# A change to a kernel

A Trainium2 kernel in raw Bass. Each change is traced through the code before it is run; then its result is given, and at the end why.

## The inputs

From the reference program:

~~~python
D_MODEL = 2048
BATCH = 1
SEQ = 256
DEPTH = 1
CHUNK = 64
Q_BLOCK = 128
D_MIX = D_MODEL
M_HEADS = 4
M_DV = D_MIX // 2 // M_HEADS
M_DQK = M_DV // 2
M_QK = 2 * M_HEADS * M_DQK
CONV_W = 4
A_HEADS = 4
A_DV = D_MIX // 2 // A_HEADS
A_DQK = A_DV // 2
D_FF = -(-8 * D_MODEL // (3 * 256)) * 256
RMS_EPS = 1e-6
NEG = -1e30
IN_SIZES = (M_QK, M_HEADS * M_DV, M_HEADS * M_DV, M_HEADS, M_HEADS,
            A_HEADS * 2 * A_DQK, A_HEADS * 2 * A_DQK, A_HEADS * A_DV)
N_IN = sum(IN_SIZES)
kernel_name = 'hymba_mlstm_diffattn_block'
_drawn_inputs = setup_inputs
def setup_inputs(seed: int = 0) -> dict:
    key = jax.random.key(seed)
    ks = jax.random.split(key, 20)
    f32 = jnp.float32
    def nrm(k, shape, scale):
        return jax.random.normal(k, shape, f32) * scale
    return {
        'x': nrm(ks[0], (BATCH, SEQ, D_MODEL), 1.0),
        'norm1_w': 1.0 + nrm(ks[1], (DEPTH, D_MODEL), 0.02),
        'w_in': nrm(ks[2], (DEPTH, D_MODEL, N_IN), D_MODEL ** -0.5),
        'conv_w': nrm(ks[3], (DEPTH, CONV_W, M_QK), CONV_W ** -0.5),
        'conv_b': nrm(ks[4], (DEPTH, M_QK), 0.02),
        'i_bias': nrm(ks[5], (DEPTH, M_HEADS), 0.1),
        'f_bias': jnp.linspace(3.0, 6.0, M_HEADS, dtype=f32)[None, :] + nrm(ks[6], (DEPTH, M_HEADS), 0.1),
        'm_norm_w': 1.0 + nrm(ks[7], (DEPTH, M_HEADS, M_DV), 0.02),
        'q_norm_w': 1.0 + nrm(ks[8], (DEPTH, A_DQK), 0.02),
        'k_norm_w': 1.0 + nrm(ks[9], (DEPTH, A_DQK), 0.02),
        'lambda_q1': nrm(ks[10], (DEPTH, A_DQK), 0.1),
        'lambda_k1': nrm(ks[11], (DEPTH, A_DQK), 0.1),
        'lambda_q2': nrm(ks[12], (DEPTH, A_DQK), 0.1),
        'lambda_k2': nrm(ks[13], (DEPTH, A_DQK), 0.1),
        'a_norm_w': 1.0 + nrm(ks[14], (DEPTH, A_HEADS, A_DV), 0.02),
        'w_out': nrm(ks[15], (DEPTH, D_MIX, D_MODEL), D_MIX ** -0.5),
        'norm2_w': 1.0 + nrm(ks[16], (DEPTH, D_MODEL), 0.02),
        'w_gate': nrm(ks[17], (DEPTH, D_MODEL, D_FF), D_MODEL ** -0.5),
        'w_up': nrm(ks[18], (DEPTH, D_MODEL, D_FF), D_MODEL ** -0.5),
        'w_down': nrm(ks[19], (DEPTH, D_FF, D_MODEL), D_FF ** -0.5),
    }
def setup_inputs(seed=0):
    import zlib
    import numpy as np
    out = dict(_drawn_inputs(seed))
    spreads = {}
    factors = {'conv_b': 8.0,
     'i_bias': 8.0,
     'm_norm_w': 8.0,
     'q_norm_w': 4.743,
     'k_norm_w': 4.469,
     'a_norm_w': 5.546,
     'norm2_w': 4.558}
    for name, (base, spread) in spreads.items():
        noise = np.random.default_rng([zlib.crc32(name.encode()), seed]).standard_normal(out[name].shape)
        drawn = base * np.exp(spread * noise) if base else spread * noise
        out[name] = __import__('jax').numpy.asarray(drawn.astype(out[name].dtype))
    for name, factor in factors.items():
        out[name] = (out[name] * factor).astype(out[name].dtype)
    return out
~~~

## The kernel

This version passes the check below. Parts that the changes do not touch are left out, as marked.

~~~python
import math
from contextlib import ExitStack
import numpy as np
import concourse.bass as bass
from concourse import mybir
F32 = mybir.dt.float32
F32R = mybir.dt.float32r
ALU = mybir.AluOpType
ACT = mybir.ActivationFunctionType
AX = mybir.AxisListType
P = 128
SEQ = 256
TT = SEQ // P
D = 2048
KT = D // P
D_FF = 5632
KF = D_FF // P
NG = 512
CH = 2 * NG
HEADS = 4
DQK = 128
DV = 256
CONV_W = 4
EPS = 1e-6
NEG = -1e30
LAM_INIT = 0.8 - 0.6 * math.exp(-0.3 * 0)
SCALE = DQK ** -0.5
RAW = 4
SPLIT = 4
C_MQK, C_MV, C_MO, C_IF = 0, 1024, 2048, 3072
C_AQ, C_AK, C_AV = 3080, 4104, 5128
G_AQ, G_AK, G_AV, G_MQ, G_MK, G_MV, G_MO = 0, 2, 4, 6, 7, 8, 10
IN_COLS = [C_AQ + NG * g for g in range(6)] + [NG * g for g in range(6)]
GC = KT // 2
IN_CHUNKS = len(IN_COLS) * GC
OUT0 = IN_CHUNKS
OUT_GROUPS = D // NG
FF0 = OUT0 + OUT_GROUPS * GC
FF_SLICES = D_FF // NG
FF_CHUNKS = 2 * GC
DOWN0 = FF0 + FF_SLICES * FF_CHUNKS
DOWN_CHUNKS = KF
R_N1, R_N2, R_MN, R_AN, R_CW, R_CB, R_QN, R_KN, R_LAM = 0, 16, 32, 40, 48, 80, 88, 89, 90
N_PAR = 94
AT_PAR, AT_GATES, AT_ROWS, AT_COLS = 5, 14, 18, 28
AT_SCORE = [39 + 5 * h for h in range(HEADS)]
AT_PT = [p + 4 for p in AT_SCORE]
AT_PV = [p + 5 for p in AT_SCORE]
AT_Y = [p + 7 for p in AT_SCORE]
AT_CONV = [GC * (G_MQ + 1) + 6, GC * (G_MK + 1) + 6]
AT_MS = [73 + 4 * h for h in range(HEADS)]
AT_MPV = [p + 3 for p in AT_MS]
AT_MY = [93, 99]
LAG = 3
def hybrid_block_kernel(nc, x, norm1_w, w_in, conv_w, conv_b, i_bias, f_bias, m_norm_w, q_norm_w,
                        k_norm_w, lambda_q1, lambda_k1, lambda_q2, lambda_k2, a_norm_w, w_out,
                        norm2_w, w_gate, w_up, w_down, out):
    ctx = ExitStack()
    with ctx:
        def sb(name, shape, dt=F32, stack=ctx, parts=P):
            return stack.enter_context(nc.sbuf_tensor(name, [parts] + shape, dt))
        def sem(name):
            return ctx.enter_context(nc.semaphore(name))
# ... lines 64 to 71 left out
        gated = sb("gated", [TT, NG])
        ident = sb("ident", [P])
        par = sb("par", [N_PAR])
        small = sb("small", [168])
        ss_x = small[:, 0:8].rearrange("p (t b) -> p t b", t=TT)
# ... lines 77 to 123 left out
        par_rows = sb("par_rows", [P], F32, mix, R_N2)
# ... lines 125 to 158 left out
        acc = [ctx.enter_context(nc.psum_tensor(f"acc{i}", [P, NG], F32)) for i in range(4)]
        aux = [ctx.enter_context(nc.psum_tensor(f"aux{i}", [P, NG], F32)) for i in range(4)]
# ... lines 161 to 172 left out
        par_turned = sem("par_turned")
        par_ready = sem("par_ready")
# ... lines 175 to 178 left out
        x_squared = sem("x_squared")
# ... lines 180 to 244 left out
        def tiles(w):
            return w[0].rearrange("(k p) n -> p k n", p=P)
# ... lines 247 to 251 left out
        def _(sp):
            def load(n, src, slot, wait=True):
                if wait:
                    sp.wait_ge(lo_done, n - (RAW - 1))
                dst = w_raw[:, slot, :].rearrange("p (k n) -> p k n", k=src.shape[1])
                sp.dma_start(dst, src).then_inc(raw_landed[slot], 16)
            for g, col in enumerate(IN_COLS):
                for c in range(GC):
# ... lines 260 to 282 left out
        def _(pool):
            pool.memset(ident[:], 0.0).then_inc(zeroed, 1)
            pool.memset(causal[:], 0.0).then_inc(zeroed, 1)
            pool.memset(chunk_mask[:], 0.0).then_inc(zeroed, 1)
# ... lines 287 to 306 left out
            for src, r in rows:
                n = src.shape[0] // P
                pool.dma_start(par_rows2[r - R_N2:r - R_N2 + n, :],
                               src.rearrange("(r c) -> r c", c=P)).then_inc(par2_landed, 16)
            pool.dma_start(w_if[:], win_t[:, :, C_IF:C_IF + 8]).then_inc(wif_landed, 16)
            pool.dma_start(bias_if[:, 0:1], i_bias[0].rearrange("(h o) -> h o", o=1)).then_inc(bias_landed, 16)
            pool.dma_start(bias_if[:, 1:2], f_bias[0].rearrange("(h o) -> h o", o=1)).then_inc(bias_landed, 16)
        CONSTS = 9
        @block.tensor
        def _(pe):
            def chunk(n, slot, banks, kts, width, hi, lo, first, last, by_bank=False):
# ... lines 318 to 331 left out
                if not by_bank:
                    mm.then_inc(chunk_used, 1)
            def turn(src, banks, done):
                for t in range(TT):
                    for b in range(4):
                        mm = pe.transpose(banks[t][:, P * b:P * (b + 1)], src[:, t, P * b:P * (b + 1)], ident[:])
                mm.then_inc(done, 1)
            def turn_x(b):
                pe.wait_ge(x_landed[b], 16)
                if b >= 2:
                    pe.wait_ge(turn_lo, 2 * (b - 1))
                turn(res[:, :, NG * b:NG * (b + 1)], aux[2 * (b % 2):2 * (b % 2) + 2], turned)
            def gates():
                pe.wait_ge(wif_lo, 1)
                pe.wait_ge(turn_lo, 8)
                for t in range(TT):
                    o = aux[2][:, 16 * t:16 * t + 16]
                    for k in range(KT):
                        a, b = act_hi[:, k, P * t:P * (t + 1)], act_lo[:, k, P * t:P * (t + 1)]
                        pe.matmul(o, a, w_if_parts[:, k, :], start=(k == 0), stop=False)
                        pe.matmul(o[:, 0:8], b, w_if_parts[:, k, 0:8], start=False, stop=(k == KT - 1))
                pe.matmul(aux[2][:, 32:34], ones[:], lam_prod, start=True, stop=True).then_inc(gates_done, 1)
            def gate_rows():
                pe.wait_ge(gates_read, 1)
                for j in range(2):
                    for t in range(TT):
                        mm = pe.transpose(aux[3][0:HEADS, SEQ * j + P * t:SEQ * j + P * (t + 1)],
                                          gate_cols[:, t, HEADS * j:HEADS * (j + 1)], ident[:])
                mm.then_inc(rows_turned, 1)
            def gate_columns():
                pe.wait_ge(rows_ready, 1)
                pe.wait_ge(lam_read, 1)
                for j, row in enumerate((a_row, neg_m)):
                    for t in range(TT):
                        o = 8 * j + 4 * t
                        mm = pe.transpose(aux[2][:, o:o + 4], row[:, P * t:P * (t + 1)], ident[0:4, 0:4])
                mm.then_inc(cols_turned, 1)
            def scores(h):
                if h == 0:
                    pe.wait_ge(qk_out, 8)
                else:
                    pe.wait_ge(exped, h)
                for c in range(2):
                    b = 2 * h + c
                    pe.matmul(aux[1][:, P * c:P * (c + 1)], aq[:, b, 0:P], ak[:, b, 0:P], start=True, stop=True)
                    mm = pe.matmul(aux[0][:, SEQ * c:SEQ * (c + 1)], aq[:, b, P:SEQ], ak[:, b, :],
                                   start=True, stop=True)
                mm.then_inc(scored, 1)
            def turn_mat(h):
                pe.wait_ge(mat_ready, h + 1)
                if h:
                    pe.wait_ge(mat_out, h)
                for b in range(3):
                    mm = pe.transpose(aux[2][:, P * b:P * (b + 1)], a_mat[:, P * b:P * (b + 1)], ident[:])
                mm.then_inc(mat_turned, 1)
            def attend(h):
                pe.wait_ge(mat_out, h + 1)
                pe.wait_ge(av_ready, 2 * (h // 2 + 1))
                if h:
                    pe.wait_ge(y_mul, h)
                v = slice(DV * h, DV * (h + 1))
                pe.matmul(aux[3][:, 0:DV], a_turn[:, 0:P], av[:, 0, v], start=True, stop=True)
                pe.matmul(aux[3][:, DV:2 * DV], a_turn[:, P:2 * P], av[:, 0, v], start=True, stop=False)
                pe.matmul(aux[3][:, DV:2 * DV], a_turn[:, 2 * P:3 * P], av[:, 1, v],
                          start=False, stop=True).then_inc(pv_done, 1)
            def turn_y(h):
                pe.wait_ge(y_scaled, h + 1)
                for b in range(2):
                    for t in range(TT):
                        mm = pe.transpose(aux[3][:, SEQ * b + P * t:SEQ * b + P * (t + 1)],
                                          stage[:, t, P * b:P * (b + 1)], ident[:])
                mm.then_inc(y_turned, 1)
            def turn_mqk(j):
                pe.wait_ge(stage_ready, 10 + 2 * j)
                if j == 0:
                    pe.wait_ge(exped, HEADS)
                else:
                    pe.wait_ge(conv_done, j)
                for b in range(HEADS):
                    for t in range(TT):
                        o = SEQ * (b % 2) + P * t
                        mm = pe.transpose(aux[b // 2][:, o:o + P], stage[:, t, P * b:P * (b + 1)], ident[:])
                mm.then_inc(m_turned, 1)
            def lstm_scores(h):
                if h == 0:
                    pe.wait_ge(silu_done, 2)
                else:
                    pe.wait_ge(mw_ready, h)
                pe.matmul(aux[0][:, 0:SEQ], mk[:, h, 0:P], mq[:, h, :], start=True, stop=True)
                pe.matmul(aux[0][:, SEQ:SEQ + P], mk[:, h, P:SEQ], mq[:, h, P:SEQ], start=True, stop=True)
                pe.matmul(aux[1][:, 0:SEQ], select[:, h, :], neg_run[:], start=True,
                          stop=True).then_inc(m_scored, 1)
            def lstm_attend(h):
                pe.wait_ge(mw_ready, h + 1)
                pe.wait_ge(mv_ready, 2 * (h // 2 + 1))
                if h == 0:
                    pe.wait_ge(y_mul, HEADS)
                else:
                    pe.wait_ge(mnum_read, 2 * h)
                    pe.wait_ge(msq_done, h)
                pe.matmul(aux[2][:, 0:DV + 1], m_w[:, 0:P], mv[:, 0, h, :], start=True, stop=True)
                pe.matmul(aux[3][:, 0:DV + 1], m_w[:, P:2 * P], mv[:, 0, h, :], start=True, stop=False)
                pe.matmul(aux[3][:, 0:DV + 1], m_w[:, 2 * P:3 * P], mv[:, 1, h, :], start=False,
                          stop=True).then_inc(mpv_done, 1)
            pe.wait_ge(const_ready, CONSTS)
            pe.wait_ge(par_landed, 16)
            pe.transpose(aux[3][:, 0:R_N2], par_rows[:], ident[0:R_N2, 0:R_N2]).then_inc(par_turned, 1)
            turn_x(0)
            pe.wait_ge(par_ready, 1)
            turn_x(1)
            for n in range(IN_CHUNKS):
                g, c = n // GC, n % GC
                if c == 0 and g >= 2:
                    pe.wait_ge(acc_free, g - 1)
                if g == 0 and c % 2 == 0:
                    pe.wait_ge(turn_lo, c + 2)
                banks = acc[2 * (g % 2):2 * (g % 2) + 2]
                chunk(n, n % SPLIT, [[b] for b in banks], (2 * c, 2 * c + 1), 1, act_hi, act_lo,
                      c == 0, c == GC - 1)
                if n in (0, 2):
                    turn_x(2 + n // 2)
                if n == AT_PAR:
                    pe.wait_ge(par2_landed, 16 * 11)
                    pe.wait_ge(turn_lo, 6)
                    pe.transpose(aux[0][:, 0:N_PAR - R_N2], par_rows2[:],
                                 ident[0:N_PAR - R_N2, 0:N_PAR - R_N2]).then_inc(par_turned, 1)
                if n == AT_GATES:
                    gates()
# ... lines 460 to 463 left out
                if 1 <= g <= 4 and c == LAG:
# ... lines 465 to 467 left out
                    else:
                        pe.wait_ge(par_ready, 2)
                    turn(stage, aux[0:2], qk_turned)
                for h in range(HEADS):
                    if n == AT_SCORE[h]:
                        scores(h)
                    if n == AT_PT[h]:
                        turn_mat(h)
                    if n == AT_PV[h]:
                        attend(h)
                    if n == AT_Y[h]:
                        turn_y(h)
                    if n == AT_MS[h]:
                        lstm_scores(h)
                    if n == AT_MPV[h]:
                        lstm_attend(h)
                if g in (G_MQ + 1, G_MK + 1) and c == LAG:
                    turn_mqk(g - G_MQ - 1)
                if n == AT_MY[0]:
                    pe.wait_ge(stage_ready, 14)
                    turn(stage, aux[0:2], turned)
            for n in range(OUT0, FF0):
                g, c = divmod(n - OUT0, GC)
                if c == 0:
                    if g < 2:
                        pe.wait_ge(acc_free, len(IN_COLS) - 1 + g)
                    else:
                        pe.wait_ge(x1_ready, 2 * (g - 1))
# ... lines 496 to 533 left out
            def turn_hidden(i):
                pe.wait_ge(hid_ready, i * 2)
                if isinstance(i, int):
                    pe.wait_ge(hid_lo_done, i * 2 - 2)
                else:
                    pe.wait_ge(hid_lo_done, i * 2 - 2 + 2 * 0)
                turn(stage, aux[0:2], hid_turned)
# ... lines 541 to 544 left out
            for p in range(2):
                first_banks = [[acc[0], aux[2]], [acc[1], aux[3]]]
                last_banks = [[acc[2], aux[0]], [acc[3], aux[1]]]
                for k in range(KF):
                    if p == 0 and k == 0:
# ... lines 550 to 559 left out
        def _(act):
            steps = [0]
            def then(ins):
                steps[0] += 1
                ins.then_inc(act_step, 1)
                act.wait_ge(act_step, steps[0])
            def split_hi(n, slot):
                use = (n - slot) // RAW + 1 if isinstance(n, int) else None
                if use is not None:
                    act.wait_ge(raw_landed[slot], 16 * use)
                else:
                    raise NotImplementedError
                if n >= SPLIT:
                    act.wait_ge(chunk_used, n - (SPLIT - 1))
                act.activation(w_hi[:, slot, :], w_raw[:, slot, :], ACT.Copy).then_inc(hi_done, 1)
            def turned_hi(dst, j, wait, t):
                act.wait_ge(scaled_ready, j)
                act.activation(dst, scaled[:, t, :].rearrange("p (k s) -> p k s", k=4),
                               ACT.Copy).then_inc(turn_hi, 1)
            act.dma_start(par_rows[R_N1:R_N1 + KT, :], norm1_w[0].rearrange("(r c) -> r c", c=P)).then_inc(par_landed, 16)
            def x_hi(b):
                for t in range(TT):
                    turned_hi(act_hi[:, 4 * b:4 * b + 4, P * t:P * (t + 1)], 2 * b + t + 1, None, t)
                for t in range(TT):
                    act.activation(gated[:, t, :], res[:, t, NG * b:NG * (b + 1)], ACT.Square,
                                   accum_out=ss_x[:, t, b:b + 1]).then_inc(x_squared, 1)
            def par_copy(j):
                act.wait_ge(par_turned, j + 1)
                cols, src = [(slice(0, R_N2), aux[3]), (slice(R_N2, N_PAR), aux[0])][j]
                act.activation(par[:, cols], src[:, 0:cols.stop - cols.start], ACT.Copy).then_inc(par_ready, 1)
            def small_work(n):
                g, c = n // GC, n % GC
                if n in (1, 3, 5):
                    x_hi((n + 1) // 2)
                if n == 6:
                    act.wait_ge(x_tot, 1)
                    act.wait_ge(const_ready, CONSTS)
                    act.activation(root, tot, ACT.Sqrt, bias=eps, scale=1.0 / D).then_inc(x_root, 1)
                if n == 8:
                    par_copy(1)
                if n == 8:
                    act.wait_ge(wif_landed, 16)
                    act.activation(w_if_parts[:, :, 0:8], w_if[:], ACT.Copy).then_inc(wif_hi, 1)
                if 1 <= g <= 4 and c == LAG - 1:
                    act.wait_ge(chunk_used, g * GC)
                    banks = acc[2 * ((g - 1) % 2):2 * ((g - 1) % 2) + 2]
                    for t in range(TT):
                        act.activation(gated[:, t, :], banks[t][:], ACT.Square).then_inc(squared, 1)
                if 1 <= g <= 4 and c == LAG:
                    act.wait_ge(qk_var, g)
# ... lines 610 to 618 left out
                if 5 <= g <= 10 and c == LAG - 1:
                    act.wait_ge(chunk_used, g * GC)
                    banks = acc[2 * ((g - 1) % 2):2 * ((g - 1) % 2) + 2]
                    for t in range(TT):
                        if g - 1 < G_MQ:
                            o = NG * (g - 1 - G_AV)
                            dst, src, done = av[:, t, o:o + NG], banks[t][:], av_ready
                        elif g - 1 < G_MV:
                            dst, src, done = stage[:, t, :], banks[t][:], stage_ready
                            act.wait_ge(y_turned, 3 if g - 1 == G_MQ else 4)
                        else:
                            o = 2 * (g - 1 - G_MV)
                            dst = mv[:, t, o:o + 2, 0:DV]
                            src, done = banks[t][:].rearrange("p (h d) -> p h d", h=2), mv_ready
                        act.activation(dst, src, ACT.Copy, scale=r1[:, t:t + 1]).then_inc(done, 1)
                if n == AT_GATES + LAG:
                    act.wait_ge(gates_read, 1)
                    act.activation(lam_exp, aux[2][:, 32:34], ACT.Exp).then_inc(lam_exped, 1)
                if n == AT_ROWS + LAG:
                    act.wait_ge(f_ready, 1)
                    then(act.activation(f_exp[:], f_abs[:], ACT.Exp, scale=-1.0))
                    act.activation(f_ln[:], f_exp[:], ACT.Ln, bias=one_col[0:HEADS, :]).then_inc(ln_ready, 1)
                if n == AT_COLS + LAG:
                    act.wait_ge(cols_read, 1)
                    act.activation(exp_nm, aux[2][:, 8:16], ACT.Exp).then_inc(cols_read, 1)
                for h in range(HEADS):
                    if n == AT_SCORE[h] + LAG:
                        act.wait_ge(maxed, h + 1)
                        if h:
                            act.wait_ge(mat_ready, h)
                        for c in range(2):
                            act.activation(probs[:, c, 0:P], aux[1][:, P * c:P * (c + 1)], ACT.Exp,
                                           bias=a_nmax[:, c:c + 1], scale=SCALE, accum_out=a_sum[:, c:c + 1])
                            e = act.activation(probs[:, c, P:P + SEQ], aux[0][:, SEQ * c:SEQ * (c + 1)], ACT.Exp,
                                               bias=a_nmax[:, 2 + c:3 + c], scale=SCALE,
                                               accum_out=a_sum[:, 2 + c:3 + c])
                        e.then_inc(exped, 1)
                    if n == AT_PT[h] + 1:
# ... lines 657 to 659 left out
                        act.activation(a_turn[:], aux[2][:, 0:P + SEQ], ACT.Copy).then_inc(mat_out, 1)
                    if n == AT_PV[h] + 2:
                        act.wait_ge(pv_done, h + 1)
                        for t in range(TT):
# ... lines 664 to 667 left out
                    if n == AT_Y[h] + LAG:
                        act.wait_ge(y_mul, h + 1)
                        act.activation(y_hi[:, 8 + 2 * h:10 + 2 * h, :],
                                       scaled[:, 0, :].rearrange("p (k s) -> p k s", k=2),
                                       ACT.Copy).then_inc(y_hi_done, 1)
                if g in (G_MQ + 1, G_MK + 1) and c == 2 * LAG:
                    j = g - G_MQ - 1
                    act.wait_ge(m_turned, j + 1)
                    if j:
                        act.wait_ge(silu_done, j)
                    for b in range(HEADS):
                        act.activation(conv[:, b, :], aux[b // 2][:, SEQ * (b % 2):SEQ * (b % 2 + 1)],
                                       ACT.Identity, bias=par[:, R_CB + 4 * j + b:R_CB + 4 * j + b + 1],
                                       scale=par[:, R_CW + 24 + 4 * j + b:R_CW + 24 + 4 * j + b + 1]
                                       ).then_inc(conv_first, 1)
                if n in (AT_CONV[0] + 2, AT_CONV[1] + 2):
                    j = int(n > AT_CONV[0] + 2)
                    act.wait_ge(conv_done, j + 1)
                    act.activation((mk if j else mq)[:], conv[:], ACT.Silu).then_inc(silu_done, 1)
                for h in range(HEADS):
                    if n == AT_MS[h] + LAG:
                        act.wait_ge(m_masked, h + 1)
                        if h:
                            act.wait_ge(mw_ready, h)
                        act.activation(m_exp[:, 0:SEQ], m_arg[:, 0:SEQ], ACT.Exp, bias=a_col[:, h:h + 1])
                        act.activation(m_exp[:, SEQ:SEQ + P], m_arg[:, SEQ:SEQ + P], ACT.Exp,
                                       bias=a_col[:, 4 + h:5 + h]).then_inc(m_exped, 1)
                    if n == AT_MPV[h] + LAG:
                        for t in range(TT):
                            act.wait_ge(mnum_read, 2 * h + t + 1)
# ... lines 698 to 701 left out
                        s.then_inc(msq_done, 1)
                if n == AT_MPV[3] + LAG:
                    act.wait_ge(m_var, 1)
                    act.activation(m_root, m_v2, ACT.Sqrt, bias=eps, scale=1.0 / DV).then_inc(m_rooted, 1)
                if n in (AT_MY[0] - 1, AT_MY[1] - 1):
                    j = int(n > AT_MY[0])
                    act.wait_ge(chunk_used, (G_MO + j + 1) * GC)
                    if j:
                        act.wait_ge(stage_ready, 14)
                    for t in range(TT):
                        act.activation(gated[:, t, :], acc[2 * j + t][:], ACT.Sigmoid,
                                       scale=r1[:, t:t + 1]).then_inc(sig_done, 1)
                if n in (AT_MY[0] + LAG, AT_MY[1] + LAG):
                    j = int(n > OUT0)
                    for t in range(TT):
                        turned_hi(y_hi[:, 4 * j:4 * j + 4, P * t:P * (t + 1)], 9 + 2 * j + t, None, t)
            def x1_squares(g):
                act.wait_ge(x1_ready, 2 * g + 2)
                for t in range(TT):
                    s = act.activation(gated[:, t, :], res[:, t, NG * g:NG * (g + 1)], ACT.Square,
                                       accum_out=ss_x1[:, t, g:g + 1])
                s.then_inc(x1_squared, 1)
            def x1_hi(g):
                for t in range(TT):
                    turned_hi(act_hi[:, 4 * g:4 * g + 4, P * t:P * (t + 1)], 13 + 2 * g + t, None, t)
            def hidden_hi(i):
                act.wait_ge(hid_turned, i)
                for t in range(TT):
                    act.activation(hid_hi[:, bass.ds(i * 4 - 4, 4), P * t:P * (t + 1)],
                                   aux[t][:].rearrange("p (k s) -> p k s", k=4), ACT.Copy).then_inc(hid_hi_done, 1)
            def gate(i, first):
                act.wait_ge(chunk_used, i * FF_CHUNKS + (FF0 + GC))
                if not first:
                    act.wait_ge(hid_ready, i * 2)
                for t in range(TT):
                    act.activation(gated[:, t, :], acc[t][:], ACT.Silu, scale=r2[:, t:t + 1]).then_inc(gate_act, 1)
            par_copy(0)
            x_hi(0)
            for n in range(FF0):
                split_hi(n, n % SPLIT)
                small_work(n)
                if n > OUT0 + GC and (n - OUT0) % GC == LAG - 1:
                    x1_squares((n - OUT0) // GC - 1)
                if n > OUT0 + GC and (n - OUT0) % GC == 2 * LAG:
                    x1_hi((n - OUT0) // GC - 1)
            def ff_slice(i, first):
                for c in range(FF_CHUNKS):
                    act.wait_ge(raw_landed[c % RAW], i * (16 * FF_CHUNKS // RAW) + 16 * ((FF0 + c) // RAW + 1))
                    act.wait_ge(chunk_used, i * FF_CHUNKS + (FF0 + c - (SPLIT - 1)))
                    act.activation(w_hi[:, c % SPLIT, :], w_raw[:, c % RAW, :], ACT.Copy).then_inc(hi_done, 1)
# ... lines 752 to 771 left out
        def _(dve):
            steps = [0]
            def then(*instructions):
                for ins in instructions:
                    steps[0] += 1
                    ins.then_inc(dve_step, 1)
                dve.wait_ge(dve_step, steps[0])
            def split_lo(n, slot):
                dve.wait_ge(hi_done, n + 1)
                dve.tensor_tensor(w_lo[:, slot, :], w_raw[:, slot, :], w_hi[:, slot, :].bitcast(F32),
                                  ALU.subtract).then_inc(lo_done, 1)
            counts = {"scaled": 0, "turned": 0}
            def turned_out(banks, w, hi, lo):
                counts["turned"] += 1
                dve.wait_ge(turned, counts["turned"])
                if counts["scaled"]:
                    dve.wait_ge(turn_lo, counts["scaled"])
                for t in range(TT):
                    weights = par[:, w:w + 4].unsqueeze(2).to_broadcast([P, 4, P])
                    dve.tensor_tensor(scaled[:, t, :].rearrange("p (k s) -> p k s", k=4),
                                      banks[t][:].rearrange("p (k s) -> p k s", k=4), weights,
                                      ALU.mult).then_inc(scaled_ready, 1)
                for t in range(TT):
                    counts["scaled"] += 1
                    dve.wait_ge(turn_hi, counts["scaled"])
                    tok = slice(P * t, P * (t + 1))
                    dve.tensor_tensor(lo[:, :, tok], scaled[:, t, :].rearrange("p (k s) -> p k s", k=4),
                                      hi[:, :, tok].bitcast(F32), ALU.subtract).then_inc(turn_lo, 1)
            def x_block(b):
                turned_out(aux[2 * (b % 2):2 * (b % 2) + 2], R_N1 + 4 * b,
                           act_hi[:, 4 * b:4 * b + 4, :], act_lo[:, 4 * b:4 * b + 4, :])
            def small_work(n):
                g, c = n // GC, n % GC
                if n in (1, 3, 5):
                    x_block((n + 1) // 2)
                if n == 6:
                    dve.wait_ge(x_squared, 8)
                    dve.tensor_reduce(tot, ss_x, AX.X, ALU.add).then_inc(x_tot, 1)
                    dve.wait_ge(x_root, 1)
                    then(dve.reciprocal(r1, root))
                    dve.scalar_tensor_tensor(out=r1sq, in0=r1, scalar=1.0 / DQK, in1=r1, op0=ALU.mult,
                                             op1=ALU.mult).then_inc(r1_ready, 1)
                if n == 8:
                    dve.wait_ge(par_ready, 2)
                    dve.wait_ge(wif_hi, 1)
                    dve.tensor_tensor(w_if_parts[:, :, 8:16], w_if[:], w_if_parts[:, :, 0:8].bitcast(F32), ALU.subtract)
                    dve.tensor_tensor(lam_prod, par[:, R_LAM:R_LAM + 2], par[:, R_LAM + 2:R_LAM + 4],
                                      ALU.mult).then_inc(wif_lo, 1)
                if 1 <= g <= 4 and c == LAG - 1:
                    for t in range(TT):
                        dve.wait_ge(squared, 2 * (g - 1) + t + 1)
                        then(dve.tensor_reduce(qk_ss[:, 4 * t:4 * t + 4],
                                               gated[:, t, :].rearrange("p (h d) -> p h d", h=4), AX.X, ALU.add))
                    dve.wait_ge(r1_ready, 1)
                    for t in range(TT):
                        v = dve.tensor_scalar(qk_v[:, 4 * t:4 * t + 4], qk_ss[:, 4 * t:4 * t + 4],
                                              r1sq[:, t:t + 1], None, ALU.mult)
                    v.then_inc(qk_var, 1)
                if 1 <= g <= 4 and c == LAG:
                    dve.wait_ge(qk_rooted, g)
                    then(dve.reciprocal(qk_f, qk_root))
                    then(dve.tensor_tensor(qk_n, qk_f, qk_f, ALU.mult))
                    then(dve.scalar_tensor_tensor(out=qk_n, in0=qk_v, scalar=EPS, in1=qk_n, op0=ALU.add,
                                                  op1=ALU.mult))
                    then(dve.tensor_scalar(qk_n, qk_n, -0.5, 1.5, ALU.mult, ALU.add))
                    then(*[dve.scalar_tensor_tensor(out=qk_f[:, 4 * t:4 * t + 4], in0=qk_f[:, 4 * t:4 * t + 4],
                                                    scalar=r1[:, t:t + 1], in1=qk_n[:, 4 * t:4 * t + 4],
                                                    op0=ALU.mult, op1=ALU.mult) for t in range(TT)])
                    banks = acc[2 * ((g - 1) % 2):2 * ((g - 1) % 2) + 2]
                    if g >= 2:
                        dve.wait_ge(qk_turned, g - 1)
# ... lines 843 to 880 left out
                for h in range(HEADS):
                    if n == AT_SCORE[h] + LAG:
                        dve.wait_ge(scored, h + 1)
                        t0 = aux[1][:, 0:SEQ].rearrange("p (c k) -> p c k", c=2)
                        t1 = aux[0][:].rearrange("p (c k) -> p c k", c=2)
                        then(dve.tensor_tensor(t0[:, :, 64:P], t0[:, :, 64:P], chunk_mask[:], ALU.add),
                             dve.tensor_tensor(t1[:, :, 192:SEQ], t1[:, :, 192:SEQ], chunk_mask[:], ALU.add))
                        then(dve.tensor_reduce(a_max[:, 0:2], t0, AX.X, ALU.max),
                             dve.tensor_reduce(a_max[:, 2:4], t1, AX.X, ALU.max))
                        dve.tensor_scalar(a_nmax, a_max, -SCALE, None, ALU.mult).then_inc(maxed, 1)
                        dve.wait_ge(exped, h + 1)
                        then(dve.reciprocal(a_rec, a_sum))
                        then(*[dve.tensor_scalar(a_mix[:, t:t + 1], a_rec[:, 2 * t + 1:2 * t + 2], neg_lam,
                                                 None, ALU.mult) for t in range(TT)])
                        parts = (slice(0, P), slice(P, P + SEQ))
                        then(*[dve.tensor_scalar(a_tmp[:, parts[t]], probs[:, 1, parts[t]], a_mix[:, t:t + 1],
                                                 None, ALU.mult) for t in range(TT)])
                        if h:
                            dve.wait_ge(mat_turned, h)
                        for t in range(TT):
                            m = dve.scalar_tensor_tensor(out=a_mat[:, parts[t]], in0=probs[:, 0, parts[t]],
                                                         scalar=a_rec[:, 2 * t:2 * t + 1], in1=a_tmp[:, parts[t]],
                                                         op0=ALU.mult, op1=ALU.add)
                        m.then_inc(mat_ready, 1)
                    if n == AT_PV[h] + 2:
                        dve.wait_ge(y_squared, h + 1)
                        then(dve.reciprocal(y_rec, y_root))
                        then(dve.tensor_scalar(y_f, y_rec, 1.0 - LAM_INIT, None, ALU.mult))
                        dve.wait_ge(qk_turned, 4)
                        if h:
                            dve.wait_ge(y_turned, h)
                        if h == HEADS - 1:
                            dve.wait_ge(m_turned, 1)
                        for t in range(TT):
# ... lines 915 to 917 left out
                    if n == AT_Y[h] + LAG:
# ... lines 919 to 923 left out
                        dve.wait_ge(y_hi_done, h + 1)
                        ks = slice(8 + 2 * h, 10 + 2 * h)
                        dve.tensor_tensor(y_lo[:, ks, :], scaled[:, 0, :].rearrange("p (k s) -> p k s", k=2),
                                          y_hi[:, ks, :].bitcast(F32), ALU.subtract).then_inc(y_lo_done, 1)
                for j, start in enumerate(AT_CONV):
                    if n in (start, start + 1, start + 2):
                        shift = n - start + 1
# ... lines 931 to 942 left out
                            dve.wait_ge(dve_step, steps[0])
                    if n == start + 2:
                        tap.then_inc(conv_done, 1)
                for h in range(HEADS):
                    if n == AT_MS[h] + LAG:
                        dve.wait_ge(m_scored, h + 1)
                        dve.tensor_tensor(m_arg[:, 0:SEQ], aux[1][:, 0:SEQ], causal[:], ALU.add)
                        dve.tensor_tensor(m_arg[:, SEQ:SEQ + P], aux[1][:, P:SEQ], causal[:, 0:P],
                                          ALU.add).then_inc(m_masked, 1)
                        dve.wait_ge(m_exped, h + 1)
                        if h:
                            dve.wait_ge(mpv_done, h)
                        dve.scalar_tensor_tensor(out=m_w[:], in0=aux[0][:, 0:P + SEQ], scalar=SCALE, in1=m_exp[:],
                                                 op0=ALU.mult, op1=ALU.mult).then_inc(mw_ready, 1)
                    if n == AT_MPV[h] + LAG:
                        dve.wait_ge(mpv_done, h + 1)
                        for t in range(TT):
                            dve.tensor_copy(m_num[:, t, h, :], aux[2 + t][:, 0:DV + 1]).then_inc(mnum_read, 1)
                if n == AT_MPV[3] + LAG:
                    dve.wait_ge(mnum_read, 8)
                    dve.wait_ge(msq_done, 4)
# ... lines 964 to 973 left out
                    then(dve.tensor_tensor(m_rec, m_rec, m_v, ALU.mult))
                if n in (AT_MY[0] - 1, AT_MY[1] - 1):
                    j = int(n > AT_MY[0])
                    if j:
                        dve.wait_ge(turned, 5)
# ... lines 979 to 981 left out
                        dve.wait_ge(sig_done, 2 * j + t + 1)
                        for b in range(2):
                            h = 2 * j + b
                            s = dve.scalar_tensor_tensor(
                                out=stage[:, t, DV * b:DV * (b + 1)], in0=m_num[:, t, h, 0:DV],
                                scalar=m_rec[:, 4 * t + h:4 * t + h + 1], in1=gated[:, t, DV * b:DV * (b + 1)],
                                op0=ALU.mult, op1=ALU.mult)
                        s.then_inc(stage_ready, 1)
                if n in (AT_MY[0] + LAG, AT_MY[1] + LAG):
                    j = int(n > OUT0)
                    turned_out(aux[0:2], R_MN + 4 * j, y_hi[:, 4 * j:4 * j + 4, :], y_lo[:, 4 * j:4 * j + 4, :])
            def free_group(n):
                g, c = n // GC, n % GC
                if 1 <= g <= len(IN_COLS) and c == LAG + 1:
                    last = {G_AQ: (stage_ready, 2), G_AQ + 1: (stage_ready, 4), G_AK: (stage_ready, 6),
                            G_AK + 1: (stage_ready, 8), G_AV: (av_ready, 2), G_AV + 1: (av_ready, 4),
                            G_MQ: (stage_ready, 10), G_MK: (stage_ready, 12), G_MV: (mv_ready, 2),
                            G_MV + 1: (mv_ready, 4), G_MO: (sig_done, 2), G_MO + 1: (sig_done, 4)}[g - 1]
                    dve.wait_ge(*last)
                    dve.sem_inc(acc_free, 1)
            def x1_group(g):
                dve.wait_ge(chunk_used, OUT0 + (g + 1) * GC)
                for t in range(TT):
                    r = res[:, t, NG * g:NG * (g + 1)]
                    dve.tensor_tensor(r, r, acc[2 * (g % 2) + t][:], ALU.add).then_inc(x1_ready, 1)
            def x1_block(g):
                turned_out(aux[0:2], R_N2 + 4 * g, act_hi[:, 4 * g:4 * g + 4, :], act_lo[:, 4 * g:4 * g + 4, :])
            def hidden(i):
                dve.wait_ge(chunk_used, i * FF_CHUNKS + FF0)
                dve.wait_ge(gate_act, i * 2)
                if isinstance(i, int):
                    dve.wait_ge(hid_turned, i - 1)
                for t in range(TT):
                    dve.scalar_tensor_tensor(out=stage[:, t, :], in0=acc[2 + t][:], scalar=r2[:, t:t + 1],
                                             in1=gated[:, t, :], op0=ALU.mult, op1=ALU.mult).then_inc(hid_ready, 1)
            def hidden_lo(i):
                for t in range(TT):
                    dve.wait_ge(hid_hi_done, i * 2 + (t - 1))
                    ks, tok = bass.ds(i * 4 - 4, 4), slice(P * t, P * (t + 1))
                    dve.tensor_tensor(hid_lo[:, ks, tok], aux[t][:].rearrange("p (k s) -> p k s", k=4),
                                      hid_hi[:, ks, tok].bitcast(F32), ALU.subtract).then_inc(hid_lo_done, 1)
            dve.wait_ge(par_ready, 1)
            x_block(0)
            for n in range(FF0):
                split_lo(n, n % SPLIT)
                small_work(n)
                free_group(n)
                if n > OUT0 + GC and (n - OUT0) % GC == LAG - 1:
                    x1_group((n - OUT0) // GC - 1)
                if n > OUT0 + GC and (n - OUT0) % GC == 2 * LAG:
                    x1_block((n - OUT0) // GC - 1)
            def ff_slice(i, first):
                for c in range(FF_CHUNKS):
                    split_lo(i * FF_CHUNKS + (FF0 + c), c % SPLIT)
                    if first and c == LAG - 1:
# ... lines 1037 to 1051 left out
            def output(p):
                banks = [[acc[0], acc[1], aux[2], aux[3]], [acc[2], acc[3], aux[0], aux[1]]][p]
                for j in range(4):
                    if p:
                        dve.wait_ge(bank_done, j + 1)
                    else:
                        dve.wait_ge(chunk_used, DOWN0 + KF)
                    col, t = CH * p + NG * (j // 2), j % 2
                    r = res[:, t, col:col + NG]
                    dve.tensor_tensor(r, r, banks[j][:], ALU.add).then_inc(out_ready, 1)
# ... lines 1062 to 1070 left out
_INS = ['x', 'norm1_w', 'w_in', 'conv_w', 'conv_b', 'i_bias', 'f_bias', 'm_norm_w', 'q_norm_w', 'k_norm_w',
        'lambda_q1', 'lambda_k1', 'lambda_q2', 'lambda_k2', 'a_norm_w', 'w_out', 'norm2_w', 'w_gate',
        'w_up', 'w_down']
def kernel(**inputs):
# ... lines 1075 to 1078 left out
    for name in _INS:
        a = np.ascontiguousarray(inputs[name])
        arrays[f"in_{name}"] = a
        args.append(nc.dram_tensor(f"in_{name}", a.shape, mybir.dt.from_np(a.dtype), kind="ExternalInput").ap())
    args.append(nc.dram_tensor("out_0", (1, SEQ, D), F32, kind="ExternalOutput").ap())
# ... lines 1084 to 1087 left out
~~~

## The check

Each version is built for the chip and then run in the instruction-level simulator with its race detector on. The run must end, and the outputs must be finite and agree with the reference within bounds. A version can fail by a data race, a semaphore race, a deadlock, NaN or inf, wrong values, a read of memory that it has not written, or a refusal by the build. The simulator fills memory that was never written with NaN and refuses most reads of bytes that still belong to an earlier tile.

## Change 1, to the kernel above

~~~diff
--- before.py
+++ after.py
@@ -47,10 +47,10 @@
 AT_PT = [p + 4 for p in AT_SCORE]
 AT_PV = [p + 5 for p in AT_SCORE]
 AT_Y = [p + 7 for p in AT_SCORE]
-AT_CONV = [GC * (G_MQ + 1) + 6, GC * (G_MK + 1) + 6]
+AT_CONV = [GC * (G_MQ + 1) + 7, GC * (G_MK + 1) + 7]
 AT_MS = [73 + 4 * h for h in range(HEADS)]
-AT_MPV = [p + 3 for p in AT_MS]
-AT_MY = [93, 99]
+AT_MPV = [p + 4 for p in AT_MS]
+AT_MY = [94, 99]
 LAG = 3
 def hybrid_block_kernel(nc, x, norm1_w, w_in, conv_w, conv_b, i_bias, f_bias, m_norm_w, q_norm_w,
                         k_norm_w, lambda_q1, lambda_k1, lambda_q2, lambda_k2, a_norm_w, w_out,
@@ -435,9 +435,8 @@
                           stop=True).then_inc(mpv_done, 1)
             pe.wait_ge(const_ready, CONSTS)
             pe.wait_ge(par_landed, 16)
-            pe.transpose(aux[3][:, 0:R_N2], par_rows[:], ident[0:R_N2, 0:R_N2]).then_inc(par_turned, 1)
+            pe.transpose(acc[3][:, 0:R_N2], par_rows[:], ident[0:R_N2, 0:R_N2]).then_inc(par_turned, 1)
             turn_x(0)
-            pe.wait_ge(par_ready, 1)
             turn_x(1)
             for n in range(IN_CHUNKS):
                 g, c = n // GC, n % GC
@@ -580,24 +579,28 @@
             def x_hi(b):
                 for t in range(TT):
                     turned_hi(act_hi[:, 4 * b:4 * b + 4, P * t:P * (t + 1)], 2 * b + t + 1, None, t)
-                for t in range(TT):
+            def x_squares(b):
+                for t in range(TT):
+                    if b:
+                        act.wait_ge(x_squared, 2 * b - 1 + t)
                     act.activation(gated[:, t, :], res[:, t, NG * b:NG * (b + 1)], ACT.Square,
                                    accum_out=ss_x[:, t, b:b + 1]).then_inc(x_squared, 1)
             def par_copy(j):
                 act.wait_ge(par_turned, j + 1)
-                cols, src = [(slice(0, R_N2), aux[3]), (slice(R_N2, N_PAR), aux[0])][j]
+                cols, src = [(slice(0, R_N2), acc[3]), (slice(R_N2, N_PAR), aux[0])][j]
                 act.activation(par[:, cols], src[:, 0:cols.stop - cols.start], ACT.Copy).then_inc(par_ready, 1)
             def small_work(n):
                 g, c = n // GC, n % GC
                 if n in (1, 3, 5):
                     x_hi((n + 1) // 2)
-                if n == 6:
+                if n in (2, 4, 6, 7):
+                    x_squares((2, 4, 6, 7).index(n))
+                if n == 8:
                     act.wait_ge(x_tot, 1)
                     act.wait_ge(const_ready, CONSTS)
                     act.activation(root, tot, ACT.Sqrt, bias=eps, scale=1.0 / D).then_inc(x_root, 1)
-                if n == 8:
+                if n == 9:
                     par_copy(1)
-                if n == 8:
                     act.wait_ge(wif_landed, 16)
                     act.activation(w_if_parts[:, :, 0:8], w_if[:], ACT.Copy).then_inc(wif_hi, 1)
                 if 1 <= g <= 4 and c == LAG - 1:
@@ -642,7 +645,7 @@
                     act.wait_ge(cols_read, 1)
                     act.activation(exp_nm, aux[2][:, 8:16], ACT.Exp).then_inc(cols_read, 1)
                 for h in range(HEADS):
-                    if n == AT_SCORE[h] + LAG:
+                    if n == AT_SCORE[h] + LAG + 1:
                         act.wait_ge(maxed, h + 1)
                         if h:
                             act.wait_ge(mat_ready, h)
@@ -685,7 +688,7 @@
                     act.wait_ge(conv_done, j + 1)
                     act.activation((mk if j else mq)[:], conv[:], ACT.Silu).then_inc(silu_done, 1)
                 for h in range(HEADS):
-                    if n == AT_MS[h] + LAG:
+                    if n == AT_MS[h] + LAG + 1:
                         act.wait_ge(m_masked, h + 1)
                         if h:
                             act.wait_ge(mw_ready, h)
@@ -736,9 +739,10 @@
                 for t in range(TT):
                     act.activation(gated[:, t, :], acc[t][:], ACT.Silu, scale=r2[:, t:t + 1]).then_inc(gate_act, 1)
             par_copy(0)
-            x_hi(0)
             for n in range(FF0):
                 split_hi(n, n % SPLIT)
+                if n == 0:
+                    x_hi(0)
                 small_work(n)
                 if n > OUT0 + GC and (n - OUT0) % GC == LAG - 1:
                     x1_squares((n - OUT0) // GC - 1)
@@ -804,14 +808,14 @@
                 g, c = n // GC, n % GC
                 if n in (1, 3, 5):
                     x_block((n + 1) // 2)
-                if n == 6:
+                if n == 8:
                     dve.wait_ge(x_squared, 8)
                     dve.tensor_reduce(tot, ss_x, AX.X, ALU.add).then_inc(x_tot, 1)
                     dve.wait_ge(x_root, 1)
                     then(dve.reciprocal(r1, root))
                     dve.scalar_tensor_tensor(out=r1sq, in0=r1, scalar=1.0 / DQK, in1=r1, op0=ALU.mult,
                                              op1=ALU.mult).then_inc(r1_ready, 1)
-                if n == 8:
+                if n == 9:
                     dve.wait_ge(par_ready, 2)
                     dve.wait_ge(wif_hi, 1)
                     dve.tensor_tensor(w_if_parts[:, :, 8:16], w_if[:], w_if_parts[:, :, 0:8].bitcast(F32), ALU.subtract)
@@ -827,7 +831,7 @@
                         v = dve.tensor_scalar(qk_v[:, 4 * t:4 * t + 4], qk_ss[:, 4 * t:4 * t + 4],
                                               r1sq[:, t:t + 1], None, ALU.mult)
                     v.then_inc(qk_var, 1)
-                if 1 <= g <= 4 and c == LAG:
+                if 1 <= g <= 4 and c == LAG + 1:
                     dve.wait_ge(qk_rooted, g)
                     then(dve.reciprocal(qk_f, qk_root))
                     then(dve.tensor_tensor(qk_n, qk_f, qk_f, ALU.mult))
@@ -888,6 +892,7 @@
                         then(dve.tensor_reduce(a_max[:, 0:2], t0, AX.X, ALU.max),
                              dve.tensor_reduce(a_max[:, 2:4], t1, AX.X, ALU.max))
                         dve.tensor_scalar(a_nmax, a_max, -SCALE, None, ALU.mult).then_inc(maxed, 1)
+                    if n == AT_SCORE[h] + LAG + 1:
                         dve.wait_ge(exped, h + 1)
                         then(dve.reciprocal(a_rec, a_sum))
                         then(*[dve.tensor_scalar(a_mix[:, t:t + 1], a_rec[:, 2 * t + 1:2 * t + 2], neg_lam,
@@ -902,7 +907,7 @@
                                                          scalar=a_rec[:, 2 * t:2 * t + 1], in1=a_tmp[:, parts[t]],
                                                          op0=ALU.mult, op1=ALU.add)
                         m.then_inc(mat_ready, 1)
-                    if n == AT_PV[h] + 2:
+                    if n == AT_PV[h] + LAG:
                         dve.wait_ge(y_squared, h + 1)
                         then(dve.reciprocal(y_rec, y_root))
                         then(dve.tensor_scalar(y_f, y_rec, 1.0 - LAM_INIT, None, ALU.mult))
@@ -949,6 +954,7 @@
                         dve.tensor_tensor(m_arg[:, 0:SEQ], aux[1][:, 0:SEQ], causal[:], ALU.add)
                         dve.tensor_tensor(m_arg[:, SEQ:SEQ + P], aux[1][:, P:SEQ], causal[:, 0:P],
                                           ALU.add).then_inc(m_masked, 1)
+                    if n == AT_MS[h] + LAG + 1:
                         dve.wait_ge(m_exped, h + 1)
                         if h:
                             dve.wait_ge(mpv_done, h)
@@ -992,7 +998,7 @@
                     turned_out(aux[0:2], R_MN + 4 * j, y_hi[:, 4 * j:4 * j + 4, :], y_lo[:, 4 * j:4 * j + 4, :])
             def free_group(n):
                 g, c = n // GC, n % GC
-                if 1 <= g <= len(IN_COLS) and c == LAG + 1:
+                if 1 <= g <= len(IN_COLS) and c == LAG + 2:
                     last = {G_AQ: (stage_ready, 2), G_AQ + 1: (stage_ready, 4), G_AK: (stage_ready, 6),
                             G_AK + 1: (stage_ready, 8), G_AV: (av_ready, 2), G_AV + 1: (av_ready, 4),
                             G_MQ: (stage_ready, 10), G_MK: (stage_ready, 12), G_MV: (mv_ready, 2),
@@ -1020,10 +1026,11 @@
                     ks, tok = bass.ds(i * 4 - 4, 4), slice(P * t, P * (t + 1))
                     dve.tensor_tensor(hid_lo[:, ks, tok], aux[t][:].rearrange("p (k s) -> p k s", k=4),
                                       hid_hi[:, ks, tok].bitcast(F32), ALU.subtract).then_inc(hid_lo_done, 1)
-            dve.wait_ge(par_ready, 1)
-            x_block(0)
             for n in range(FF0):
                 split_lo(n, n % SPLIT)
+                if n == 0:
+                    dve.wait_ge(par_ready, 1)
+                    x_block(0)
                 small_work(n)
                 free_group(n)
                 if n > OUT0 + GC and (n - OUT0) % GC == LAG - 1:
~~~

### Trace

1. The diff, in order.
 - Constants: `AT_CONV` 62/70 to 63/71; `AT_MPV` 76,80,84,88 to 77,81,85,89; `AT_MY[0]` 93 to 94.
 - PE prologue: the first `par_rows` transpose goes to `acc[3]`, and `pe.wait_ge(par_ready, 1)` is removed.
 - ACT: `x_hi` is split into `x_hi` and `x_squares` (`gated`, `ss_x`, `x_squared`); `par_copy(0)` reads `acc[3]`; the root moves to n=8; `par_copy(1)` and the `w_if` copy move to n=9.
 - ACT: the softmax and mLSTM exponentials move to `LAG + 1`; `x_hi(0)` follows `split_hi(0)`.
 - DVE: total and `r1` at n=8; `w_if` low part at n=9; the qk scaling at `c == LAG + 1`; the second halves of score and mLSTM work at `LAG + 1`; the y scaling at `AT_PV + LAG`; `free_group` at `LAG + 2`; `x_block(0)` after `split_lo(0)`.

2. Is `acc[3]` overwritten before `par_copy(0)` reads it? Its next writer is group 1, at n=8. At n=0, PE takes `pe.wait_ge(turn_lo, 2)`. Those increments come from `x_block(0)`, which DVE runs after `dve.wait_ge(par_ready, 1)`. The read is complete by then. `turn_x(1)` writes `aux[2:4]`, which no longer hold parameters, so the removed wait guards nothing there.

3. Does the new prologue order lock? PE does both turns without DVE, then stops at turn_lo 2. ACT does `par_copy(0)`, `split_hi(0)`, `x_hi(0)`. DVE waits hi_done 1, then scales block 0. PE needs nothing more to feed them. Blocks 1, 2 and 3 come at n=1, 3 and 5, and the chunk waits at n=2, 4 and 6 ask for turn_lo 4, 6 and 8. The counts fit.

4. Are the `gated` rewrites ordered in `x_squares`? For (b,t), the previous write of the same half makes x_squared 2(b-1)+t+1, which equals `2 * b - 1 + t`. For b=1: 1, 2; for b=3: 5, 6. The last two increments give 8, which DVE awaits at n=8. ACT awaits `x_tot` at n=8, before the next `gated` write at n=10. `res` was seen through the turned, scaled_ready chain, since `x_hi(b)` precedes every `x_squares(b)`.

5. Does `par_copy(1)` at n=9 lose its bank? `aux[0]` was filled after n=5. The next write is the stage turn at n=11, whose `else` arm is `pe.wait_ge(par_ready, 2)`. That closes it.

6. How far may a producer lag PE? `act.wait_ge(chunk_used, n - (SPLIT - 1))` lets ACT reach n=m+4 while PE stands after chunk m; DVE follows ACT. The qk stage write at 8g+4 serves PE after chunk 8g+3, and the frees at 8g+5 precede PE's need at 8(g+1). Both are within reach. The bodies of `chunk` and parts of both `small_work` functions are left out, so their inner waits are not judged.

7. Attention, head 3: scores PE 54, mask and max DVE 57, exp ACT 58, `mat_ready` DVE 58, turn PE 58, attend PE 59, scale DVE 62, `turn_y` PE 61. At DVE 57 the h=2 scaling precedes the h=3 mask. It needs y_squared 3 from ACT 56, and y_turned 2 from PE 51. At 58 ACT needs maxed 4 from DVE 57, then DVE needs exped 4. At 62 DVE also needs m_turned 1, issued by PE at 59. `turn_y` at PE 61 waits for the scaling at DVE 62, a later step but within the reach of step 6; no other wait listed here points to a later step.

8. Convolution taps run at 63..65 and 71..73. `turn_mqk(1)` at 67 needs conv_done 1 from 65. `lstm_scores(0)` at 73 needs silu_done 2, made by ACT at 73 after conv_done 2 from DVE 73. PE waits after its chunk, so both can reach that step.

9. mLSTM heads: at PE 77, `lstm_attend(0)` needs mw_ready 1 (DVE 77), then `lstm_scores(1)` needs the same. ACT 77 needs m_masked 1 from DVE 76. Attend(1) at 81 needs mnum_read 2 and msq_done 1, both from step 80. Attend(3) is at 89; copies and variance are at 92. `m_w` is rewritten only after mpv_done h, and `m_exp` only after mw_ready h.

10. The gate stage: ACT and DVE work at `AT_MY[0] - 1` = 93 and `int(n > AT_MY[0])` gives 0. The `free_group` at 93 waits sig_done 2, made by ACT at 93. PE turns `stage` into `aux[0:2]` after chunk 94, giving turned 5.

11. Which half is taken at `AT_MY[0] + LAG`? Both engines use `j = int(n > OUT0)`. OUT0 is 12*8 = 96. The old n was 93+3 = 96, and 96 > 96 is false, so j=0. The new n is 94+3 = 97, so j=1. The first visit is now taken for the second half. Does that give wrong numbers, or does it stop?

12. DVE at 97: `turned_out` sets counts["turned"] to 5 and passes, waits turn_lo 8, and issues two multiplies. Four x blocks gave scaled_ready 8, so it becomes 10. Then counts["scaled"] is 9 and DVE waits turn_hi 9.
 ACT at 97: `turned_hi(..., 9 + 2*j + t, None, t)` with j=1, t=0 runs `act.wait_ge(scaled_ready, 11)`. The count is 10.
 turn_hi 9 can come only from ACT behind that wait, and scaled_ready 11 only from DVE's next `turned_out`. The bases agree with the printed counts: 9 for the first gate block, 13 for `x1_hi(0)`. The attention path uses y_mul and y_hi_done instead.

13. Can PE or SP free it? Neither increments scaled_ready or turn_hi in printed code. PE runs a few chunks past 97 on what is already split and then starves. The wrong y_hi half is never reached by ACT.

14. Weighing: the relaxed schedule moves close through their semaphores, and the move to `acc[3]` closes through turn_lo. The comparison against OUT0 is different: it is certain on every schedule, and it stops ACT at scaled_ready 11 against 10 and DVE at turn_hi 9 against 8. No earlier race or bad value was found. The forecast is a deadlock at n=97.

Verdict before the run: it deadlocks (chance of passing: 3 in 100).

### Result

The version deadlocked.

~~~text
DeadlockException: Deadlock detected!
simulate(): machine quiescent with 45 timeline(s) still parked — deadlock:
  core 0 I-2452: parked on SemWait { wait: SyncWait { sync_type: semaphore, id: 105, ant_name: Some("lo_done"), wait_mode: sem_ge_imm, wait_value: Some(99), wait_reg: None }, receive_overhead_ns: 29 }
  core 0 I-2470: parked on DeviceA
~~~

## Trying a fix

Steps 11 and 12 found this fault. I-2452 waits for lo_done 99, one past the 98 reached after `split_lo(97)`; the I-2470 line is cut. A repair must give j=0 at 97 and j=1 at 102 in both engines, keeping `AT_MY[0]` at 94.

~~~diff
--- before.py
+++ after.py
@@ -716,5 +716,5 @@
                                        scale=r1[:, t:t + 1]).then_inc(sig_done, 1)
                 if n in (AT_MY[0] + LAG, AT_MY[1] + LAG):
-                    j = int(n > OUT0)
+                    j = int(n > AT_MY[0] + LAG)
                     for t in range(TT):
                         turned_hi(y_hi[:, 4 * j:4 * j + 4, P * t:P * (t + 1)], 9 + 2 * j + t, None, t)
@@ -995,5 +995,5 @@
                         s.then_inc(stage_ready, 1)
                 if n in (AT_MY[0] + LAG, AT_MY[1] + LAG):
-                    j = int(n > OUT0)
+                    j = int(n > AT_MY[0] + LAG)
                     turned_out(aux[0:2], R_MN + 4 * j, y_hi[:, 4 * j:4 * j + 4, :], y_lo[:, 4 * j:4 * j + 4, :])
             def free_group(n):
~~~

At 97 ACT now asks for scaled_ready 9 and 10, which the two DVE multiplies give, and at 102 for 11 and 12. DVE scales the first half out of `aux[0:2]` at 97, before it rewrites `stage` at 98. The sig_done 4 free at 101 precedes PE's need at 104. The risk is a left-out output-projection line that needs the first half earlier, or a race past 97 that the stop hid; both look unlikely. Chance of passing: 87 in 100.

The patched version passed the check.

The patched version passes, which confirms that the two comparisons were the fault; it was not run on a chip. The patch cures the fault: it adds no wait and gives up no part of change 1. The ACT and DVE hunks were run only together, so neither is proven alone. The fear of a left-out output-projection line or a hidden race past 97 was a guess, and no such failure showed in the simulator.

## Why change 1 failed

Two engines stop for good when each waits for a count whose remaining increments lie behind the other's wait; the rule comes from the code. In the passing kernel only the strict comparison protected the lines: the first visit fell on 96, equal to `OUT0`, and `n > OUT0` was false. A chip would hang too (not run); the Trainium skill's "Debugging Trainium Hangs" lists unsatisfiable semaphore waits as a cause.

The trace in hindsight. Step 11 decided it by comparing 97 with `OUT0`, and step 12 carried the index into ACT's wait and took DVE's from counts["scaled"]; both recount correctly.

Step 13 is false in "PE runs a few chunks past 97 on what is already split": DVE stopped after `split_lo(97)`, so chunk 97 is the last one split.

Step 5 rested on a left-out condition, since only the `else` arm with `par_ready` 2 is printed. Step 6 rightly left the body of `chunk` open. The patched version keeps the rest of change 1 and passes, which supports steps 2 to 10 in the simulator only.

To carry over. When a schedule constant is moved, re-evaluate every comparison that derives an index from the step number, especially against an unrelated constant such as `OUT0`, and carry the new index into the semaphore targets.
